# A change to a kernel

A Trainium2 kernel in Tile. Each change is traced through the code before it is run; then its result is given, and at the end why.

## The inputs

From the reference program:

~~~python
D_MODEL = 1024
BATCH = 1
SEQ = 512
DEPTH = 2
A_HEADS = 8
A_HEAD_DIM = 64
A_WIDTH = A_HEADS * A_HEAD_DIM
A_DECAY_LORA = 64
A_ICLR_LORA = 64
A_VRES_LORA = 32
A_GATE_LORA = 128
A_GN_EPS = 64e-5
B_HEADS = 8
B_NOPE_DIM = 64
B_ROPE_DIM = 32
B_V_DIM = 64
B_Q_RANK = 384
B_KV_RANK = 256
B_WIDTH = B_HEADS * B_V_DIM
ROPE_THETA = 10000.0
Q_BLOCK = 128
C_HEADS = 4
C_EXPAND = 128
C_HEAD_DIM = 128
C_FDIM = C_HEADS * C_EXPAND
C_WIDTH = C_HEADS * C_HEAD_DIM
C_CHUNK = 64
C_MIN_FORGET = 1e-6
D_FF = 2816
N_BRANCH = 3
MACARON_WEIGHT = 0.5
NORM_EPS = 1e-6
A_SPLITS = (A_WIDTH, A_WIDTH, A_WIDTH, A_DECAY_LORA, A_ICLR_LORA, A_GATE_LORA)
REST_SPLITS = (B_Q_RANK, B_KV_RANK, B_ROPE_DIM, C_FDIM, C_FDIM, C_WIDTH, C_WIDTH, N_BRANCH * D_MODEL)
A_COLS = sum(A_SPLITS)
N_IN = A_COLS + sum(REST_SPLITS)
kernel_name = 'hybrid_rwkv7_mla_hgrn2_macaron'
~~~

The reference program's inputs, by name, type and shape:

~~~text
x: float32 [1, 512, 1024]
positions: int32 [1, 512]
ffn1_pre_g: float32 [2, 1024]
ffn1_post_g: float32 [2, 1024]
ffn1_w_gate: float32 [2, 1024, 2816]
ffn1_w_up: float32 [2, 1024, 2816]
ffn1_w_down: float32 [2, 2816, 1024]
mix_pre_g: float32 [2, 1024]
mix_post_g: float32 [2, 1024]
w_in: float32 [2, 1024, 7584]
rwkv_mu: float32 [2, 1792]
rwkv_w0: float32 [2, 512]
rwkv_w_up: float32 [2, 64, 512]
rwkv_a0: float32 [2, 512]
rwkv_a_up: float32 [2, 64, 512]
rwkv_g_up: float32 [2, 128, 512]
rwkv_k_k: float32 [2, 512]
rwkv_k_a: float32 [2, 512]
rwkv_r_k: float32 [2, 8, 64]
rwkv_gn_g: float32 [2, 512]
rwkv_gn_b: float32 [2, 512]
rwkv_vres_down: float32 [1, 1024, 32]
rwkv_vres_mu: float32 [1, 32]
rwkv_vres_up: float32 [1, 32, 512]
rwkv_v0: float32 [1, 512]
rwkv_out: float32 [2, 512, 1024]
mla_q_norm_g: float32 [2, 384]
mla_w_uq: float32 [2, 384, 768]
mla_kv_norm_g: float32 [2, 256]
mla_w_ukv: float32 [2, 256, 1024]
mla_out: float32 [2, 512, 1024]
hgrn_lower_bounds: float32 [2, 512]
hgrn_norm_g: float32 [2, 128]
hgrn_out: float32 [2, 512, 1024]
w_o: float32 [2, 1024, 1024]
ffn2_pre_g: float32 [2, 1024]
ffn2_post_g: float32 [2, 1024]
ffn2_w_gate: float32 [2, 1024, 2816]
ffn2_w_up: float32 [2, 1024, 2816]
ffn2_w_down: float32 [2, 2816, 1024]
~~~

## The kernel

This version passes the check below. Parts that the changes do not touch are left out, as marked.

~~~python
from contextlib import ExitStack, contextmanager
import math
from functools import partial
from itertools import chain
import numpy as np
import concourse.bass as bass
import concourse.tile as tile
from concourse import mybir
from concourse._compat import with_exitstack
F32 = mybir.dt.float32
F32R = mybir.dt.float32r
I32 = mybir.dt.int32
AF = mybir.ActivationFunctionType
ALU = mybir.AluOpType
AX = mybir.AxisListType
PSUM = bass.MemoryType.PSUM
DRAM = bass.MemoryType.DRAM
P = 128
D = 1024
T = 512
L = 2
NT = T // P
KD = D // P
FF = 2816
NF = FF // P
EPS = 1e-6
CH = 64
NC = T // CH
GN_EPS = 64e-5
KS = 2.0 ** 10
DECAY = math.exp(-0.5)
VEC = {}
# ... lines 33 to 40 left out
NVEC = _r + 5
CONST = {}
# ... lines 43 to 48 left out
NCONST = _c
BANKS = {"pj": (0, 1), "a": (2, 3, 4), "z": (5,), "n": (6,), "y": (7,), "all": tuple(range(8)),
         "t0": (0, 1), "t1": (2, 3), "t2": (4, 5), "t3": (6, 7)}
PLAIN = 2
PUMP = {
# ... lines 54 to 57 left out
def make_consts():
    c = np.zeros((P, NCONST), np.float32)
    def put(name, a):
        s, n = CONST[name]
        c[:a.shape[0], s:s + n] = a
# ... lines 63 to 65 left out
    put("ident", np.eye(P))
    put("tri", np.where(t < 64, s % 64 < t, s % 64 <= t % 64))
    put("ones64", same64)
    put("ones", np.ones((P, P)))
    put("ident64", (s % 64) == (np.arange(64)[None, :]))
    put("scan", np.broadcast_to((np.arange(256) % 64 != 0), (P, 256)))
    put("base", ((s // 8) == (t // 8)) & (s <= t))
    for h in (16, 8):
# ... lines 74 to 79 left out
    put("freq", np.tile(inv, 8)[:, None])
    put("sign", np.where((i % 64 >= 32) & (i % 64 < 48), -1.0, 1.0)[:, None])
    return c
class Core:
    def __init__(self, ctx, tc, args, consts):
# ... lines 85 to 87 left out
        self.sb = ctx.enter_context(tc.tile_pool(name="sb", bufs=1))
        self.dram = ctx.enter_context(tc.tile_pool(name="scratch", bufs=1, space=DRAM))
        self.banks = ctx.enter_context(tc.tile_pool(name="ps", bufs=1, space=PSUM))
# ... lines 91 to 93 left out
        self.tile([P, 96], "pad0")
        self.cst = self.tile([P, -(-NCONST // 128) * 128], "consts")
        self.nc.sync.dma_start(out=self.cst[:, :P], in_=consts[:, :P])
        self.mhalf = self.tile([P, 1], "mhalf")
        self.gn_eps, self.eps = self.tile([P, 1], "gneps"), self.tile([P, 1], "eps")
        for _ in range(4):
            self.tile([P, 2], "ss", bufs=4), self.tile([P, 1], "rs", bufs=4)
        self.tile([P, 40], "pad1")
        self.nc.gpsimd.memset(self.mhalf, -0.5)
    def name(self, base):
        self.n += 1
        return f"{base}_{self.n}"
    def tile(self, shape, tag, dt=F32, bufs=1):
        return self.sb.tile(list(shape), dt, tag=tag, name=self.name(tag), bufs=bufs)
    def t2(self, dt=F32, shape=(P, T)):
        return self.tile(shape, "t", dt, bufs=7)
    def m4(self, shape, dt=F32):
        return self.tile(shape, "m", dt, bufs=4)
    def slot(self, i, shape=(P, 4, T), dt=F32):
        return self.tile(shape, f"s{i}", dt)
    def psum(self, use, shape=(P, 512)):
        banks = BANKS[use]
        i = self.turn.get(use, 0)
        self.turn[use] = i + 1
        tag = f"b{banks[i % len(banks)]}"
        return self.banks.tile(list(shape), F32, tag=tag, name=self.name(tag))
    def c(self, name, rows=P):
        s, n = CONST[name]
        return self.cst[:rows, s:s + n]
    def vec(self, name, l, j=0, n=1):
        r, k = VEC[name]
        return self.vt[:, r + l * k + j:r + l * k + j + n]
    def setup(self):
# ... lines 127 to 141 left out
        self.vt = self.tile([P, P], "vt")
        ps = self.psum("a", (P, P))
        self.transpose(ps, rows)
        nc.vector.tensor_copy(self.vt, ps)
        nc.gpsimd.memset(self.gn_eps, GN_EPS)
        nc.gpsimd.memset(self.eps, EPS)
        self.ones, self.ones64 = self.tile([P, P], "ones", F32R), self.tile([P, P], "ones64", F32R)
        nc.vector.tensor_copy(self.ones, self.c("ones"))
        nc.vector.tensor_copy(self.ones64, self.c("ones64"))
        r, k = VEC["rwkv_mu"]
        self.omu = self.tile([P, L * k + 1], "omu")
        nc.vector.tensor_scalar(self.omu[:, :L * k], self.vt[:, r:r + L * k], -1.0, 1.0, op0=ALU.mult, op1=ALU.add)
        r, k = VEC["rwkv_vres_mu"]
        nc.vector.tensor_scalar(self.omu[:, L * 14:], self.vt[:, r:r + 1], -1.0, 1.0, op0=ALU.mult, op1=ALU.add)
        r, k = VEC["rwkv_k_k"]
        self.k_k = self.tile([P, L * k], "kk")
        nc.vector.tensor_scalar(self.k_k, self.vt[:, r:r + L * k], KS, None, op0=ALU.mult)
        r, k = VEC["rwkv_k_a"]
        self.oka = self.tile([P, L * k], "oka")
        nc.vector.tensor_scalar(self.oka, self.vt[:, r:r + L * k], -1.0, 1.0, op0=ALU.mult, op1=ALU.add)
    def chunk_sums(self, x):
        for i in range(2):
            c = slice(256 * i, 256 * i + 256)
            self.nc.vector.tensor_tensor_scan(x[:, c], self.c("scan"), x[:, c], 0.0, op0=ALU.mult, op1=ALU.add)
    def transpose(self, out, x):
        self.nc.tensor.transpose(out, x, self.c("ident"))
    def split(self, hi, lo, src):
        self.nc.scalar.copy(hi, src)
        self.nc.vector.tensor_sub(lo, src, hi.bitcast(F32))
    def sums(self, ones, x):
        ps, hi, lo = self.psum("a"), self.t2(F32R), self.t2(F32R)
        self.split(hi, lo, x)
        self.nc.tensor.matmul(ps, ones, hi, start=True, stop=False)
        self.nc.tensor.matmul(ps, ones, lo, start=False, stop=True)
        return ps
    def zeros_after(self, x):
        z = self.tile([P, 1], "z0", bufs=2)
        self.nc.vector.tensor_scalar(z, x[:, 0:1], 0.0, None, op0=ALU.mult)
        return z
    def load(self, src, kc, cols, row0=0, col0=0):
        st = self.tile([P, kc, cols], "ws", bufs=2)
        self.nc.sync.dma_start(out=st, in_=src[row0:row0 + kc * P, col0:col0 + cols].rearrange("(k p) c -> p k c", p=P))
        return st
    def wtiles(self, shape):
        return self.tile(shape, "wh", F32R, bufs=3), self.tile(shape, "wl", F32R, bufs=3)
    def part(self, st, slot=None):
        if slot is None:
            hi, lo = self.wtiles(st.shape)
        else:
            both = self.slot(slot, (P, 2, *st.shape[1:]), F32R)
            hi, lo = both[:, 0], both[:, 1]
        self.split(hi, lo, st)
        return hi, lo
    def columns(self, src, kc, cols, col0=0):
        st = self.load(src, kc, cols, col0=col0)
        for s in range(cols // P):
            yield self.part(st[:, :, s * P:(s + 1) * P])
    def mm3(self, out, whi, wlo, xhi, xlo, start, stop, **kw):
        nc = self.nc
        nc.tensor.matmul(out, whi, xhi, start=start, stop=False, **kw)
        nc.tensor.matmul(out, whi, xlo, start=False, stop=False, **kw)
        nc.tensor.matmul(out, wlo, xhi, start=False, stop=stop, **kw)
    def proj(self, ps, w, xhi, xlo, kc=KD):
        wh, wl = w
        for k in range(kc):
            self.mm3(ps, wh[:, k, :], wl[:, k, :], xhi[:, k, :], xlo[:, k, :], k == 0, k == kc - 1)
    def spill(self, ps, dst):
        f = self.tile(ps.shape, "f", bufs=2)
        self.nc.scalar.copy(f, ps)
        self.nc.sync.dma_start(out=dst, in_=f)
    def bcast_gain(self, g):
        t = self.m4((P, D))
        self.nc.sync.dma_start(out=t, in_=g.rearrange("(o d) -> o d", o=1).broadcast_to([P, D]))
        return t
    def rstd(self, halves, w=1.0, beside=lambda i: None):
        nc = self.nc
        ss, r = self.tile([P, 2], "ss", bufs=4), self.tile([P, 1], "rs", bufs=4)
        for i, x in enumerate(halves):
            nc.scalar.activation(self.t2(), x, AF.Square, scale=1.0 / (32.0 * w), accum_out=ss[:, i:i + 1])
            beside(i)
        nc.gpsimd.tensor_scalar(r, ss[:, 0:1], ss[:, 1:2], EPS / (w * w), op0=ALU.add, op1=ALU.add)
        nc.gpsimd.tensor_tensor(r, r, self.mhalf, op=ALU.pow)
        return r
    HALVES = (slice(0, 512), slice(512, 1024))
    def norm(self, h, g, xn):
        r = self.rstd([h[:, c] for c in self.HALVES])
        for c in self.HALVES:
            self.nc.vector.scalar_tensor_tensor(xn[:, c], h[:, c], r, g[:, c], op0=ALU.mult, op1=ALU.mult)
    def spread(self, xn, t, xhi, xlo):
        for half in range(2):
            pt = self.psum(f"t{t}", (P, 4, P))
            for k in range(4):
                kk = half * 4 + k
                self.transpose(pt[:, k, :], xn[:, kk * P:(kk + 1) * P])
            self.split(xhi[:, half * 4:half * 4 + 4, t * P:(t + 1) * P], xlo[:, half * 4:half * 4 + 4, t * P:(t + 1) * P], pt)
    def postnorm(self, h, y, g, w, yg):
        nc = self.nc
        r = self.rstd(y, w, lambda i: nc.vector.tensor_mul(yg[:, self.HALVES[i]], y[i], g[:, self.HALVES[i]]))
        for c in self.HALVES:
            nc.vector.scalar_tensor_tensor(h[:, c], yg[:, c], r, h[:, c], op0=ALU.mult, op1=ALU.add)
class Rwkv:
    def lora_weights(self, l):
        nc = self.nc
        wa = self.t2()
        nc.sync.dma_start(out=wa[0:64, :], in_=self.a["rwkv_w_up"][l])
        nc.sync.dma_start(out=wa[64:128, :], in_=self.a["rwkv_a_up"][l])
        return wa
    def mix(self, dst, ps, mu, omu):
        nc = self.nc
        nc.scalar.activation(dst, ps, AF.Identity, scale=omu)
        nc.vector.scalar_tensor_tensor(dst[:, 1:], ps[:, :T - 1], mu, dst[:, 1:], op0=ALU.mult, op1=ALU.add)
    def rwkv_proj(self, l, xhi, xlo, vres=None):
        nc = self.nc
        S = self.S = {}
        S["lora"], S["gl"] = self.t2(), self.t2()
        S["r"], S["k"], S["v"] = self.slot(0), self.slot(1), self.slot(2)
        rkv = (S["r"], S["k"], S["v"])
        of = lambda f: [partial(f, p, l) for p in range(4)]
        sq, keys, rs, vs = of(self.prep_k), of(self.prep_keys), of(self.prep_r), of(self.prep_v)
        then = {13: (partial(self.prep_lora, l),), 4: sq[0:1], 5: sq[1:2], 6: sq[2:3], 7: (sq[3], partial(self.prep_norms, l)),
# ... lines 262 to 265 left out
        for c in (6, 2, 3, 0, 1, 4, 5):
            for s, w in enumerate(self.columns(self.a["w_in"][l], KD, 256, col0=c * 256)):
                j = 2 * c + s
                ps = self.psum("pj")
# ... lines 270 to 274 left out
                late = then.get(j, ())
                self.pump("A0", j)
        for f in late:
            f()
        nc.sync.dma_start(out=self.yd, in_=S["v"])
    def prep_lora(self, l):
        nc = self.nc
        S = self.S
# ... lines 283 to 290 left out
        for p in range(4):
            for q, dst, bias in ((slice(0, 64), sw, "rwkv_w0"), (slice(64, 128), a, "rwkv_a0")):
                ps = self.psum("a")
                self.mm3(ps, *(y[q, p * P:(p + 1) * P] for y in w), *(y[q] for y in x), True, True)
                nc.scalar.activation(dst[:, p, :], ps, AF.Sigmoid, bias=self.vec(bias, l, p))
        for p in range(4):
            self.chunk_sums(sw[:, p, :])
    def prep_k(self, p, l):
        nc = self.nc
        S = self.S
        if p == 0:
            S["kk"] = self.slot(7)
            S["k_k"] = lambda p: self.k_k[:, 4 * l + p:4 * l + p + 1]
        sq = self.t2()
        nc.scalar.activation(sq, S["k"][:, p, :], AF.Square, scale=S["k_k"](p))
        ps = self.sums(self.ones64, sq)
        nc.vector.tensor_scalar(S["kk"][:, p, :], ps, 1e-24 * KS * KS, None, op0=ALU.max)
    def prep_norms(self, l):
        nc = self.nc
        S = self.S
        kk = S["kk"]
        nc.scalar.activation(kk, kk, AF.Ln)
        nc.scalar.activation(kk, kk, AF.Exp, scale=-0.5)
        self.DL = self.tile([P, 4, NC], "DL")
        S["AR"] = [self.slot(4 + i, (P, 2, 2, T)) for i in range(2)]
        S["BK"] = [self.slot(8 + i, (P, 2, NT, 4, CH)) for i in range(2)]
    def prep_keys(self, p, l):
        nc = self.nc
        S = self.S
        k, sw, a, kk = S["k"], S["sw"], S["a"], S["kk"]
        ch = lambda x: x.rearrange("p (c x) -> p c x", x=CH)
        tu = lambda x: x.rearrange("p (t u x) -> p t u x", u=2, x=CH)
        nc.vector.scalar_tensor_tensor(kk[:, p, :], k[:, p, :], S["k_k"](p), kk[:, p, :], op0=ALU.mult, op1=ALU.mult)
        al, d = S["AR"][p // 2][:, p % 2, 0], S["AR"][p // 2][:, p % 2, 1]
        bk = S["BK"][p // 2][:, p % 2]
        di = self.t2()
        nc.scalar.activation(d, sw[:, p, :], AF.Exp, scale=-DECAY)
        nc.scalar.activation(di, sw[:, p, :], AF.Exp, scale=DECAY)
        nc.vector.tensor_mul(ch(al)[:, :, 1:], ch(kk[:, p])[:, :, 1:], ch(d)[:, :, :CH - 1])
        nc.scalar.copy(ch(al)[:, :, 0:1], ch(kk[:, p])[:, :, 0:1])
        nc.vector.tensor_mul(kk[:, p], kk[:, p], a[:, p])
        nc.vector.tensor_mul(bk[:, :, 0::3, :], tu(kk[:, p]), tu(di))
        nc.scalar.activation(a[:, p, :], a[:, p, :], AF.Identity, scale=self.vec("rwkv_k_a", l, p), bias=self.oka[:, 4 * l + p:4 * l + p + 1])
        nc.vector.tensor_mul(k[:, p, :], k[:, p, :], a[:, p, :])
        nc.vector.tensor_mul(bk[:, :, 1:3, :], tu(k[:, p]), tu(di))
        nc.gpsimd.tensor_copy(self.DL[:, p], ch(d)[:, :, CH - 1])
    def prep_r(self, p, l):
        nc = self.nc
        S = self.S
        r, k, rho = S["r"], S["k"], S["AR"][p // 2][:, p % 2, 1]
        nc.vector.tensor_mul(rho, r[:, p, :], rho)
        nc.vector.scalar_tensor_tensor(r[:, p, :], r[:, p, :], self.vec("rwkv_r_k", l, p), k[:, p, :], op0=ALU.mult, op1=ALU.mult)
    def prep_v(self, p, l):
        nc = self.nc
        S = self.S
        r, v, vres = S["r"], S["v"], S["vres"]
        if p == 0:
            S["vn"] = self.slot(10, (P, NT, T))
            if vres is not None:
                S["vup"] = self.t2()
                nc.sync.dma_start(out=S["vup"][32:64, :], in_=self.a["rwkv_vres_up"][0])
        if vres is not None:
            ps = self.psum("a")
            nc.tensor.matmul(ps, S["vup"][32:64, p * P:(p + 1) * P], vres[32:64, :], start=True, stop=True)
            sg, vf = self.t2(), self.t2()
            nc.sync.dma_start(out=vf, in_=self.v_first[:, p, :])
            nc.scalar.activation(sg, ps, AF.Sigmoid, bias=self.vec("rwkv_v0", 0, p))
            nc.vector.tensor_sub(vf, vf, v[:, p, :])
            nc.vector.tensor_mul(sg, sg, vf)
            nc.vector.tensor_add(v[:, p, :], v[:, p, :], sg)
        elif l == 0:
            nc.sync.dma_start(out=self.v_first[:, p, :], in_=v[:, p, :])
        vs = self.t2(shape=(P, NT, 2, CH))
        for u in range(2):
            nc.scalar.copy(vs[:, :, 1 - u, :], v[:, p].rearrange("p (t u x) -> p t u x", u=2, x=CH)[:, :, u, :])
        ps = self.psum("a", (P, NT, 2, CH))
        for t in range(NT):
            self.transpose(ps[:, t].rearrange("p e x -> p (e x)"), vs[:, t].rearrange("p u x -> p (u x)"))
        mean = self.tile([P, 2 * NT], "mean", bufs=2)
        nc.vector.tensor_reduce(mean, ps.rearrange("p t e x -> p (t e) x"), axis=AX.X, op=ALU.add)
        nc.vector.scalar_tensor_tensor(S["vn"][:, :, p * P:(p + 1) * P].rearrange("p t (e x) -> p t e x", x=CH),
                                       mean.rearrange("p (t e) -> p t e", e=2).unsqueeze(3).broadcast_to([P, NT, 2, CH]), -1.0 / CH,
                                       ps, op0=ALU.mult, op1=ALU.add)
        ps = self.sums(self.ones64, r[:, p, :])
        nc.vector.tensor_mul(v[:, p, :], v[:, p, :], ps)
    def rwkv_invert(self):
        nc = self.nc
        S = self.S
        GM = S["GM"] = [self.slot(i, (P, 2, NC, P)) for i in (0, 1, 6, 7)]
        ad = self.m4((P, 4, 2, NT, 32))
        mask = self.c("tri").unsqueeze(1).broadcast_to([P, 4, P])
        for p in range(4):
            self.pump("A4", p)
            for i in range(2):
                ps = [self.psum("a", (P, 4, P)) for _ in range(2)]
                for c in range(4):
                    cc = 4 * i + c
                    for e in range(2):
                        q = slice(64 * e, 64 * e + 64)
                        bk = S["BK"][p // 2][q, p % 2].rearrange("p t z x -> p (t z x)")
                        nc.tensor.matmul(ps[e][:, c, :], bk[:, P * cc:P * cc + P], S["AR"][p // 2][q, p % 2, :, cc * CH:(cc + 1) * CH],
                                         start=True, stop=True)
                for e in range(2):
                    nc.vector.tensor_mul(GM[p][:, e, 4 * i:4 * i + 4, :], ps[e], mask)
            for b in range(4):
                q = slice(32 * b, 32 * b + 32)
                nc.scalar.copy(ad[q, p], GM[p][q, :, b // 2::2, 32 * (b % 2):32 * (b % 2) + 32])
        ac = [self.m4((P, 32, 32)) for _ in range(2)]
        nc.vector.transpose(out=ac[0], in_=ad.rearrange("p a e t x -> p x (a e t)"))
        a, tmp = ac
        ti = self.m4((P, 32, 32))
        nc.gpsimd.memset(ti, 0.0)
        nc.gpsimd.memset(ti.rearrange("p s t -> p (s t)")[:, ::33], 1.0)
        for j in range(31):
            if j % 4 == 0:
                self.pump("A9", j // 4)
            n, m = j + 1, 31 - j
            acol = a[:, j + 1:, j].unsqueeze(1).broadcast_to([P, n, m])
            trow = ti[:, :n, j].unsqueeze(2).broadcast_to([P, n, m])
            nc.vector.tensor_mul(tmp[:, :n, :m], acol, trow)
            nc.vector.tensor_sub(ti[:, :n, j + 1:], ti[:, :n, j + 1:], tmp[:, :n, :m])
        td, tu = self.m4((P, 32, 32)), self.m4((P, 32, 32))
        nc.vector.transpose(out=td.rearrange("p n t -> p t n"), in_=ti.rearrange("p s t -> p t s"))
        nc.vector.transpose(out=tu.rearrange("p n s -> p s n"), in_=ti)
        S["tt"] = [self.slot(2, (P, 16, P)), self.slot(3, (P, 16, P))]
        for i in range(2):
            tt = S["tt"][i]
            nc.gpsimd.memset(tt, 0.0)
            for b in range(4):
                q = slice(32 * b, 32 * b + 32)
                nc.scalar.copy(tt[q, :, q], td[q, 16 * i:16 * i + 16, :])
            self.pump("A5", i)
            n21, x = self.psum("a", (P, 16, 32)), self.t2(shape=(P, 16, 32))
            for half in range(2):
                for n in range(16):
                    h, t = 4 * i + n // 4, n % 4
                    for u in range(2):
                        up, dn = slice(64 * u, 64 * u + 32), slice(64 * u + 32, 64 * u + 64)
                        if half == 0:
                            nc.tensor.matmul(n21[dn, n, :], GM[h // 2][up, h % 2, 2 * t + u, 32:64], tu[up, 16 * i + n, :],
                                             start=True, stop=True, tile_position=(64 * u, 64 * u + 32))
                        else:
                            nc.tensor.matmul(n21[up, n, :], x[dn, n, :], tt[dn, n, dn], start=True, stop=True,
                                             tile_position=(64 * u + 32, 64 * u))
                for u in range(2):
                    up, dn = slice(64 * u, 64 * u + 32), slice(64 * u + 32, 64 * u + 64)
                    if half == 0:
                        nc.scalar.copy(x[dn], n21[dn])
                    else:
                        nc.scalar.activation(tt[up, :, dn], n21[up], AF.Copy, scale=-1.0)
        for p in range(4):
            self.pump("A6", p)
            bk = S["BK"][p // 2][:, p % 2].rearrange("p t z x -> p (t z x)")
            tmp = [self.t2() for _ in range(2)]
            for i in range(2):
                dl = self.DL[:, p, 4 * i:4 * i + 4].unsqueeze(2).broadcast_to([P, 4, P])
                nc.vector.tensor_mul(tmp[i].rearrange("p (c x) -> p c x", x=P), bk[:, 512 * i:512 * i + 512].rearrange("p (c x) -> p c x", x=P), dl)
            for i in range(2):
                ps = self.psum("a", (P, 4, P))
                for c in range(4):
                    self.transpose(ps[:, c, :], tmp[i][:, c * P:(c + 1) * P])
                nc.scalar.copy(bk[:, 512 * i:512 * i + 512].rearrange("p (c x) -> p c x", x=P), ps)
    def rwkv_scan(self, l):
        nc = self.nc
        S = self.S
        GM, vn = S["GM"], S["vn"]
        U = [slice(0, 64), slice(64, 128)]
        al = lambda p: S["AR"][p // 2][:, p % 2, 0]
        rho = lambda p: S["AR"][p // 2][:, p % 2, 1]
        bk = lambda p, c: S["BK"][p // 2][:, p % 2].rearrange("p t (u z) x -> p (t u) (z x)", u=2)[:, c]
        gv = [self.m4((P, 2, 2, NT, CH)) for _ in range(2)]
        for p in range(4):
            self.pump("A7", p)
            ps = self.psum("a", (P, 2, NT, CH))
            for e in range(2):
                h = 2 * p + e
                for t in range(NT):
                    for u in range(2):
                        nc.tensor.matmul(ps[U[u], e, t, :], GM[p][U[1 - u], e, 2 * t + u, 0:64], vn[U[1 - u], t, 64 * h:64 * h + 64], start=True, stop=True)
            nc.scalar.copy(gv[p // 2][:, p % 2], ps)
        for c in range(NC):
            self.pump("A8", c)
            t, u = c // 2, c % 2
            ck = slice(c * CH, (c + 1) * CH)
            zv = self.t2(shape=(P, 4, 2, CH))
            nc.scalar.copy(zv[U[1 - u]], vn[U[1 - u], t].rearrange("p (h e x) -> p h e x", e=2, x=CH))
            if c == 0:
                rhs = lambda p, e: gv[p // 2][U[0], p % 2, e, 0, :]
            else:
                r = self.t2(shape=(P, 4, 2, CH))
                ps = [self.psum("a", (P, 4, CH)) for _ in range(2)]
                for p in range(4):
                    for e in range(2):
                        nc.tensor.matmul(ps[e][U[u], p, :], al(p)[U[e], ck], st[U[e], 0, p, :], start=True, stop=True)
                for i in range(2):
                    for e in range(2):
                        nc.vector.tensor_add(r[U[u], 2 * i:2 * i + 2, e, :], ps[e][U[u], 2 * i:2 * i + 2, :], gv[i][U[u], :, e, t, :])
                rhs = lambda p, e: r[U[u], p, e, :]
            z = self.psum("z", (P, 4, 2, CH))
            for p in range(4):
                for e in range(2):
                    h = 2 * p + e
                    nc.tensor.matmul(z[U[u], p, e, :], S["tt"][h // 4][U[u], (h % 4) * 4 + t, U[u]], rhs(p, e), start=True, stop=True)
            nc.scalar.activation(zv[U[u]], z[U[u]], AF.Copy, scale=-1.0)
            y = self.psum("y", (P, 4, CH))
            if c < NC - 1:
                ns = self.psum("n", (P, 4, CH))
                for p in range(4):
                    for e in range(2):
                        nc.tensor.matmul(ns[U[e], p, :], bk(p, c)[:, 64 * e:64 * e + 64], zv[:, p, e, :], start=True, stop=True)
                new = self.t2(shape=(P, 2, 4, CH))
                if c == 0:
                    nc.vector.tensor_copy(new[:, 0], ns)
                else:
                    nc.vector.tensor_add(new[:, 0], ns, st[:, 1])
                if c < NC - 2:
                    nc.vector.tensor_mul(new[:, 1], new[:, 0], self.DL[:, :, c + 1:c + 2].broadcast_to([P, 4, CH]))
            for p in range(4):
                for e in range(2):
                    nc.tensor.matmul(y[U[e], p, :], zv[:, p, e, :], GM[p][:, e, c, 64:], start=p == 0, stop=c == 0 and p == 3)
            if c:
                for p in range(4):
                    for e in range(2):
                        nc.tensor.matmul(y[U[e], p, :], st[U[e], 0, p, :], rho(p)[U[e], ck], start=False, stop=p == 3)
            for i in range(2):
                nc.scalar.copy(S["AR"][i][:, :, 1, ck], y[:, 2 * i:2 * i + 2, :])
            if c < NC - 1:
                st = new
        return [rho(p) for p in range(4)]
    def rwkv_post(self, l, ps, ys, gup):
        nc = self.nc
        sqs = []
        for p, ysb in zip(ps, ys):
            sq = self.t2()
            nc.scalar.activation(sq, ysb, AF.Square)
            var = self.sums(self.ones64, sq)
            nc.scalar.activation(sq, var, AF.Ln, bias=self.gn_eps, scale=1.0 / CH)
            sqs.append(sq)
        zero = self.zeros_after(sq)
        for p, ysb, sq in zip(ps, ys, sqs):
            bv = self.t2()
            nc.sync.dma_start(out=bv, in_=self.yd[:, p, :])
            nc.scalar.activation(sq, sq, AF.Exp, scale=-0.5, bias=zero)
            nc.vector.scalar_tensor_tensor(ysb, ysb, self.vec("rwkv_gn_g", l, p), sq, op0=ALU.mult, op1=ALU.mult)
            nc.vector.scalar_tensor_tensor(bv, ysb, self.vec("rwkv_gn_b", l, p), bv, op0=ALU.add, op1=ALU.add)
            g = self.psum("a")
            nc.tensor.matmul(g, gup[:, p * P:(p + 1) * P], self.S["gl"], start=True, stop=True)
            nc.vector.tensor_mul(bv, g, bv)
            nc.sync.dma_start(out=self.yd[:, p, :], in_=bv)
    def rwkv(self, l):
        self.rwkv_invert()
        gup = self.m4((P, T))
        self.nc.sync.dma_start(out=gup, in_=self.a["rwkv_g_up"][l])
        self.rwkv_post(l, range(4), self.rwkv_scan(l), gup)
class Hgrn:
    def hgrn_bounds(self):
        nc = self.nc
        x = [self.vec("hgrn_lower_bounds", l, 0, 4) for l in range(L)]
        e = [self.tile([P, 4], f"lbe{l}") for l in range(L)]
        m = self.tile([P, 4], "lbm")
        nc.vector.tensor_max(m, x[0], x[1])
        for l in range(L):
            nc.vector.tensor_sub(e[l], x[l], m)
            nc.scalar.activation(e[l], e[l], AF.Exp)
        nc.vector.tensor_add(m, e[0], e[1])
# ... lines 556 to 559 left out
        run = self.tile([P, 4], "lbr")
        nc.vector.tensor_copy(run, e[0])
        for l in range(L):
            if l:
                nc.vector.tensor_add(run, run, e[l])
            lb, olb = self.tile([P, 4], f"lb{l}"), self.tile([P, 4], f"olb{l}")
            nc.vector.tensor_sub(lb, run, e[0])
            nc.vector.tensor_scalar(olb, lb, -1.0, 1.0, op0=ALU.mult, op1=ALU.add)
            self.lb.append(lb)
            self.olb.append(olb)
    def hgrn_values(self, l, xhi, xlo):
# ... lines 571 to 576 left out
        for i, t in ((0, 0), (0, 1), (1, 0), (0, 2), (1, 1), (1, 2), (0, 3), (1, 3)):
            ps = self.psum("pj", (P, 256))
            tk = slice(t * P, (t + 1) * P)
            for k in range(KD):
                wh, wl = ws[i][k // 4]
# ... lines 582 to 585 left out
    def hgrn_proj(self, l):
        for c in (0, 1, 2, 3, 6, 7):
            for s, w in enumerate(self.columns(self.a["w_in"][l], KD, 256, col0=2464 + 256 * c)):
                ps = self.psum("pj")
                self.proj(ps, w, self.xhi, self.xlo)
                self.spill(ps, self.cd[c // 2][:, 2 * (c % 2) + s, :])
                yield
    def hgrn(self, l):
        nc = self.nc
        q, f, vn = self.slot(0), self.slot(1), self.slot(3, (P, NT, T))
        for dst, i in ((q, 0), (f, 1), (vn, 2)):
            nc.sync.dma_start(out=dst, in_=self.cd[i])
        k, b = self.slot(4), f
# ... lines 599 to 607 left out
        for h in range(4):
            nc.vector.tensor_scalar(k[:, h, :], k[:, h, :], self.olb[l][:, h:h + 1], None, op0=ALU.mult)
            nc.vector.tensor_scalar(f[:, h, :], f[:, h, :], self.olb[l][:, h:h + 1], self.lb[l][:, h:h + 1], op0=ALU.mult, op1=ALU.add)
        nc.vector.tensor_scalar(f, f, 1e-6, None, op0=ALU.max)
        norms = self.mla_norms(l)
        nc.scalar.activation(f, f, AF.Ln)
        next(norms)
        for h in range(4):
            self.chunk_sums(f[:, h, :])
        blk = lambda a, n: a.rearrange("p h (c x) -> p (h c) x", x=n)
        acc = self.slot(2, (P, 4, NT, P))
        U = [slice(0, 64), slice(64, 128)]
        def scores(lhs, rhs, mask):
            mk = self.c(mask).bitcast(I32)
            for h in range(4):
                ps = self.psum("a", (P, NT, CH))
                for t in range(NT):
                    for u in range(2):
                        tk = slice(t * P + u * CH, t * P + u * CH + CH)
                        nc.tensor.matmul(ps[U[u], t, :], lhs[:, h, tk], rhs[:, h, tk], start=True, stop=True)
                for u in range(2):
                    nc.vector.copy_predicated(acc[U[u], h, :, U[u]], mk[U[u], U[u]].unsqueeze(1).broadcast_to([CH, NT, CH]), ps[U[u]])
        nc.gpsimd.memset(acc, 0.0)
        xq, xk = self.slot(5), self.slot(7)
        ref = blk(b, 8)[:, :, 3:4].broadcast_to([P, T // 2, 8])
        nc.vector.tensor_sub(blk(xq, 8), blk(b, 8), ref)
        nc.scalar.activation(xk, xq, AF.Exp, scale=-1.0)
# ... lines 635 to 638 left out
        scores(xk, xq, "base")
        for i, n in enumerate((32, 16, 8)):
            xs = self.slot((8, 5, 7)[i])
            m = 4 * T // (2 * n)
            ref = blk(b, 2 * n)[:, :, n - 1:n].broadcast_to([P, m, n])
            lo = lambda a: blk(a, 2 * n)[:, :, :n]
            up = lambda a: blk(a, 2 * n)[:, :, n:]
            nc.vector.tensor_sub(lo(xs), ref, lo(b))
            nc.vector.tensor_sub(up(xs), up(b), ref)
            nc.scalar.activation(xs, xs, AF.Exp)
            nc.vector.tensor_mul(lo(xs), lo(xs), lo(k))
            nc.vector.tensor_mul(up(xs), up(xs), up(q))
            self.pump("C0")
            if n < 32:
                scores(xs, xs, f"lv{n}")
                continue
            for h in range(4):
                ps = self.psum("a", (P, NT, 32))
                for t in range(NT):
                    for u in (0, 64):
                        s = t * P + u
                        nc.tensor.matmul(ps[u:u + 32, t, :], xs[:, h, s:s + 32], xs[:, h, s + 32:s + 64], start=True, stop=True, tile_position=(0, u))
                for u in (0, 64):
                    nc.vector.tensor_copy(acc[u:u + 32, h, :, u + 32:u + 64], ps[u:u + 32])
        self.pump("C1")
        kx, qx = self.slot(8), self.slot(5)
        last = blk(b, CH)[:, :, CH - 1:CH]
        nc.vector.tensor_sub(blk(kx, CH), last.broadcast_to([P, 4 * NC, CH]), blk(b, CH))
        nc.scalar.activation(kx, kx, AF.Exp)
        nc.vector.tensor_mul(kx, kx, k)
# ... lines 669 to 671 left out
        for h in range(4):
            ps = self.psum("a", (P, NT, P))
            for t in range(NT):
                self.transpose(ps[:, t, :], kx[:, h, t * P:(t + 1) * P])
            nc.scalar.copy(kn[:, h], ps)
        st = [self.slot(4, (P, 2, NC, P)), self.slot(8, (P, 2, NC, P))]
        state = lambda h, c: st[h // 2][:, h % 2, c, :]
        for t in range(NT):
            self.pump("C2", 2 * t)
            cs = (2 * t, 2 * t + 1) if t < NT - 1 else (2 * t,)
            pss = [self.psum("n" if c % 2 else "z", (P, 4, P)) for c in cs]
            for h in range(4):
                for c, ps in zip(cs, pss):
                    r = slice(64 * (c % 2), 64 * (c % 2) + 64)
                    nc.tensor.matmul(ps[:, h], kn[r, h, t, :], vn[r, t, h * P:(h + 1) * P], start=True, stop=True)
            for c, ps in zip(cs, pss):
                for h in range(4):
                    if c == 0:
                        nc.vector.tensor_copy(state(h, 1), ps[:, h])
                    else:
                        e = b[:, h, c * CH + CH - 1:(c + 1) * CH]
                        nc.vector.scalar_tensor_tensor(state(h, c + 1), state(h, c), e, ps[:, h], op0=ALU.mult, op1=ALU.add)
        y, rs = self.slot(9), []
        for h in range(4):
            self.pump("C3", h)
            o = self.psum("y" if h % 2 else "n")
            for t in range(NT):
                nc.tensor.matmul(o[:, t * P:(t + 1) * P], vn[:, t, h * P:(h + 1) * P], acc[:, h, t, :], start=True, stop=False)
                for c in (2 * t, 2 * t + 1):
                    if c:
                        nc.tensor.matmul(o[:, c * CH:(c + 1) * CH], state(h, c), qx[:, h, c * CH:(c + 1) * CH], start=False, stop=c % 2 == 1)
            nc.scalar.copy(y[:, h, :], o)
            sq = self.t2()
            nc.scalar.activation(sq, o, AF.Square, scale=P ** -0.5)
# ... lines 706 to 709 left out
        for h in range(4):
            nc.scalar.activation(rs[h], rs[h], AF.Exp, scale=-0.5, bias=zero)
            nc.vector.tensor_mul(g[:, h, :], g[:, h, :], rs[h])
            nc.vector.scalar_tensor_tensor(y[:, h, :], y[:, h, :], self.vec("hgrn_norm_g", l), g[:, h, :], op0=ALU.mult, op1=ALU.mult)
        return y
def parts(c, bits):
    out = []
    for b in bits:
        e = math.floor(math.log2(abs(c))) + 1
        q = 2.0 ** (e - b)
        v = math.floor(c / q) * q
        out.append(v)
        c -= v
    return out + [c]
class Mla:
    def rope_table(self):
        nc = self.nc
        R = slice(0, 128)
# ... lines 728 to 731 left out
        x2, n2, lo2, pi = b2[:, 0, :], b2[:, 1, :], b3[:, 0, :], b3[:, 1, :].bitcast(I32)
        nc.sync.dma_start(out=pi, in_=self.a["positions"].broadcast_to([P, T]))
        v.tensor_copy(x, pi)
        v.tensor_scalar(x, x, self.c("freq")[R], None, op0=ALU.mult)
        M = 12582912.0
        def nearest(n, x, period):
            v.tensor_scalar(n, x, 1.0 / period, M, op0=ALU.mult, op1=ALU.add)
            v.tensor_scalar(n, n, M, None, op0=ALU.subtract)
        def less(x, n, c):
            v.scalar_tensor_tensor(x, n, -c, x, op0=ALU.mult, op1=ALU.add)
        tau = 2 * math.pi
        def reduce(x, n, lo):
            p1, p2, p3 = parts(tau * 2 ** 11, (12, 12))
            nearest(n, x, tau * 2 ** 11)
            less(x, n, p1)
            less(x, n, p2)
            less(lo, n, p3)
            p1, p2, p3 = parts(tau, (12, 12))
            nearest(n, x, tau)
            less(x, n, p1)
            less(x, n, p2)
            less(lo, n, p3)
        p1, p2, p3 = parts(tau * 2 ** 21, (16, 16))
        nearest(n, x, tau * 2 ** 21)
        less(x, n, p1)
        v.tensor_scalar(x2, n, -p2, None, op0=ALU.mult)
        v.tensor_scalar(lo, n, -p3, None, op0=ALU.mult)
        reduce(x, n, lo)
        reduce(x2, n2, lo)
# ... lines 761 to 765 left out
        v.tensor_scalar(x, x, 3.1415925, -3.1415925, op0=ALU.min, op1=ALU.max)
        for C in (slice(0, 32), slice(64, 96)):
            v.scalar_tensor_tensor(b[C, 1, :], b[C, 0, :], -1.0, b[C, 0, :], op0=ALU.mult, op1=ALU.max)
            v.tensor_scalar(b[C, 0, :], b[C, 1, :], -1.0, math.pi / 2, op0=ALU.mult, op1=ALU.add)
        self.rope = self.tile([P, T], "rope")
        nc.scalar.activation(self.rope, x, AF.Sin, scale=self.c("sign"))
        bf = mybir.dt.bfloat16
        self.ident16, self.causal16 = self.tile([P, P], "ident16", bf), self.tile([P, P], "causal16", bf)
        v.tensor_copy(self.ident16, self.c("ident"))
        v.tensor_copy(self.causal16, self.c("causal"))
    def kr_proj(self, l, xhi, xlo, vdown=None):
        nc = self.nc
        st = self.tile([P, KD, 64], "ws", bufs=2)
        rows = lambda a: a.rearrange("(k p) c -> p k c", p=P)
        nc.sync.dma_start(out=st[:, :, 0:32], in_=rows(self.a["w_in"][l][:, 2432:2464]))
        nc.sync.dma_start(out=st[:, :, 32:64], in_=rows(vdown if vdown is not None else self.a["w_in"][l][:, 2432:2464]))
# ... lines 782 to 784 left out
        ps = self.psum("pj")
        self.proj(ps, (hi, lo), xhi, xlo)
        vres = None
        if vdown is not None:
            vres = self.t2()
            q = slice(32, 64)
            self.mix(vres[q], ps[q], self.vec("rwkv_vres_mu", 0)[q], self.omu[q, L * 14:])
        m = self.t2()
        nc.vector.tensor_mul(m[64:], ps[64:], self.rope[64:])
        ps = self.psum("a")
        nc.tensor.matmul(ps, self.c("fold")[64:], m[64:], start=True, stop=True)
        self.kr = self.tile([P, T], "kr")
        nc.scalar.copy(self.kr, ps)
        return vres
    def mla_proj(self, l):
        for i in range(3):
            for s, w in enumerate(self.columns(self.a["w_in"][l], KD, 256 if i < 2 else P, col0=1792 + 256 * i)):
                ps = self.psum("pj")
                self.proj(ps, w, self.xhi, self.xlo)
                self.spill(ps, self.bd[:, 2 * i + s, :])
                yield
    def mla_norms(self, l):
# ... lines 807 to 825 left out
        for r, (x, g) in zip(rs, groups):
            nc.scalar.activation(r, r, AF.Exp, scale=-0.5)
            for i in range(len(x)):
                nc.vector.scalar_tensor_tensor(x[i], x[i], self.vec(g, l, i), r, op0=ALU.mult, op1=ALU.mult)
        yield
    def mla(self, l):
# ... lines 832 to 838 left out
        vn = self.slot(5, (P, NT, T))
        N = [slice(0, 64), slice(64, 128)]
        for g in range(4):
            self.pump("B0", g)
            st = self.tile([P, 3, 2, 96], "ws", bufs=2)
# ... lines 844 to 876 left out
        for h in range(8):
# ... lines 878 to 883 left out
            mx = self.tile([P, NT], "mx", bufs=2)
            sm = self.tile([P, NT], "sm", bufs=2)
# ... lines 886 to 915 left out
    def __init__(self, make):
        self.make = make
    def __missing__(self, i):
        self[i] = self.make(i)
        return self[i]
class Trunk(Rwkv, Hgrn, Mla, Core):
    def gate_up(self, l, n, chunk):
# ... lines 923 to 945 left out
        for c in range(1, FF // 256):
# ... lines 947 to 955 left out
            else:
                if c == PLAIN:
                    A = self.token_sums()
# ... lines 959 to 963 left out
    def token_sums(self):
        nc = self.nc
        U = (slice(0, 256), slice(256, 512))
        at = lambda i, j: (self.xhi[:, 4 * j:4 * j + 4, U[i]], self.xlo[:, 4 * j:4 * j + 4, U[i]])
        whole = lambda hi, lo: (hi.bitcast(F32), lo.bitcast(F32))
        S = {"A11": at(0, 0), "A12": at(0, 1), "A22": at(1, 1)}
# ... lines 970 to 976 left out
        def put(name, i, x):
            both = self.slot(i, (P, 2, 4, 256), F32R)
            self.split(both[:, 0], both[:, 1], x)
            S[name] = both[:, 0], both[:, 1]
# ... lines 981 to 989 left out
    def seven(self, S, g, u, dst):
# ... lines 991 to 993 left out
        ps = [self.psum("all", (P, 2, 256)) for _ in range(3)]
        started = set()
        def product(i, w, x):
            wh, wl = self.part(w)
            xh, xl = S[x]
            for s in range(2):
                f = slice(s * P, (s + 1) * P)
                for k in range(4):
                    self.mm3(ps[i][:, s], wh[:, k, f], wl[:, k, f], xh[:, k], xl[:, k], i not in started, s == 1 and k == 3,
                             skip_group_check=True)
                    started.add(i)
        def keep(i):
            x = self.t2(shape=(P, 2, 256))
            nc.scalar.copy(x, ps[i])
            return x
# ... lines 1009 to 1031 left out
    def rows(self, acc, half, t, w, x, first, last):
        (wh, wl), (hh, hl) = w, x
        tk, cl = slice(t * P, (t + 1) * P), slice(half * 512, half * 512 + 512)
        self.mm3(acc[half], hh[:, tk], hl[:, tk], wh[:, cl], wl[:, cl], first, last)
# ... lines 1036 to 1050 left out
        after = []
# ... lines 1052 to 1058 left out
        self.after = after
    def catch_up(self):
        if self.after:
            self.after.pop(0)()
    def hs(self, t):
        return self.h[t // 2][:, t % 2, :]
    def between(self, t, y, g, w, gn, then=lambda t: None):
        xn = self.m4((P, D))
        self.postnorm(self.hs(t), y, g, w, xn)
        then(t)
        self.norm(self.hs(t), gn, xn)
        return lambda: self.spread(xn, t, self.xhi, self.xlo)
# ... lines 1071 to 1073 left out
        def chunk(hid, j, n):
            if n < 0:
                hh, hl = self.t2(F32R), self.t2(F32R)
            else:
                if n % 2 == 0:
                    late.append(self.slot(6 + n // 2, dt=F32R))
                hh, hl = late[-1][:, 2 * (n % 2)], late[-1][:, 2 * (n % 2) + 1]
            self.split(hh, hl, hid[j // 4][:, j % 4, :])
            return hh, hl
# ... lines 1083 to 1088 left out
        def done(t, y):
            if last:
                xn = self.m4((P, D))
                self.postnorm(self.hs(t), y, g, 0.5, xn)
                for c in (slice(0, 512), slice(512, 1024)):
                    nc.sync.dma_start(out=self.out[t * P:(t + 1) * P, c], in_=self.hs(t)[:, c])
                return lambda: None
            return self.between(t, y, g, 0.5, gn, (lambda t: nc.sync.dma_start(out=self.hd[t], in_=self.hs(t))) if n == 1 else (lambda t: None))
        self.down(NF, self.a[f"ffn{n}_w_down"][l], lambda j, n: chunk(hid, j, n) if j else self.begun, (0, 1, 2, 5), done)
    def gates(self, l):
        for j in range(3):
            for d in range(0, KD, 2):
                for s, w in enumerate(self.columns(self.a["w_in"][l], KD, 256, col0=4512 + j * D + d * P)):
                    ps = self.psum("pj")
                    self.proj(ps, w, self.xhi, self.xlo)
                    self.spill(ps, self.gd[j][:, d + s, :])
                    yield
    def fill_to(self, total):
        while self.filled < total:
            next(self.fill)
            self.filled += 1
    def pump(self, place, i=0):
        n = PUMP[place]
        self.fill_to(min(self.filled + (n if isinstance(n, int) else n[i % len(n)]), 41))
# ... lines 1113 to 1165 left out
    def run(self, out):
# ... lines 1167 to 1169 left out
        self.hd = self.dram.tile([NT, P, D], F32, name="hd")
        self.yd = self.dram.tile([P, 4, T], F32, name="yd")
        self.bd = self.dram.tile([P, 5, T], F32, name="bd")
        self.cd = [self.dram.tile([P, 4, T], F32, name=f"cd{i}") for i in range(4)]
        self.gd = [self.dram.tile([P, KD, T], F32, name=f"gd{j}") for j in range(3)]
        self.v_first = self.dram.tile([P, 4, T], F32, name="vfirst")
        self.xhi = self.tile([P, KD, T], "xhi", F32R)
        self.xlo = self.tile([P, KD, T], "xlo", F32R)
        x = lambda t: nc.sync.dma_start(out=self.hs(t), in_=self.a["x"][0][t * P:(t + 1) * P, :])
        x(0)
        self.first = [self.tile([P, KD, 256], "ws", bufs=2)]
# ... lines 1181 to 1192 left out
        self.after = []
# ... lines 1194 to 1198 left out
def kernel_body(ctx: ExitStack, tc: tile.TileContext, args, consts: bass.AP, out: bass.AP):
    Trunk(ctx, tc, args, consts).run(out)
def kernel(**inputs):
# ... lines 1202 to 1205 left out
    args = {k: nc.dram_tensor(f"in_{k}_dram", a.shape, mybir.dt.from_np(a.dtype), kind="ExternalInput").ap()
            for k, a in ((k, arrays[f"in_{k}_dram"]) for k in inputs)}
    arrays["consts_dram"] = make_consts()
    consts = nc.dram_tensor("consts_dram", (P, NCONST), F32, kind="ExternalInput").ap()
    out = nc.dram_tensor("out_0_dram", (T, D), F32, kind="ExternalOutput").ap()
# ... lines 1211 to 1215 left out
~~~

## The check

Each version is built for the chip and then run in the instruction-level simulator with its race detector on. The run must end, and the outputs must be finite and agree with the reference within bounds. A version can fail by a data race, a semaphore race, a deadlock, NaN or inf, wrong values, a read of memory that it has not written, or a refusal by the build. The simulator fills memory that was never written with NaN and refuses most reads of bytes that still belong to an earlier tile. Tile gives a tile its slot at its first write; tiles of one tag take their slots in the order in which the code first writes them, while other ready work may be reordered; a deadlock over slots is found when the kernel is built.

## Change 1, to the kernel above

~~~diff
--- before.py
+++ after.py
@@ -376,36 +376,55 @@
     def rwkv_invert(self):
         nc = self.nc
         S = self.S
-        GM = S["GM"] = [self.slot(i, (P, 2, NC, P)) for i in (0, 1, 6, 7)]
+        GA, GR = S["GA"], S["GR"] = [[self.slot(i) for i in x] for x in ((0, 1), (6, 7))]
+        U = [slice(0, 64), slice(64, 128)]
+        by8 = lambda x: x.rearrange("p (c x) -> p c x", x=CH)
+        alpha = S["alpha"] = lambda z, h: GA[h // 4][:, 2 * z + h % 2].rearrange("p (k t x) -> p k t x", k=2, x=CH)[:, h // 2 % 2]
         ad = self.m4((P, 4, 2, NT, 32))
-        mask = self.c("tri").unsqueeze(1).broadcast_to([P, 4, P])
-        for p in range(4):
-            self.pump("A4", p)
-            for i in range(2):
-                ps = [self.psum("a", (P, 4, P)) for _ in range(2)]
-                for c in range(4):
-                    cc = 4 * i + c
+        mask = [self.c("tri")[:, o].unsqueeze(1).broadcast_to([P, NC, CH]) for o in U]
+        def product(out, p, e, c, z, i):
+            bk = S["BK"][p // 2][U[e], p % 2].rearrange("p t z x -> p (t z) x")
+            nc.tensor.matmul(out[U[z]], bk[:, 2 * c + z, :], S["AR"][p // 2][U[e], p % 2, i, c * CH:(c + 1) * CH], start=True, stop=True)
+        def alphas(i, y):
+            ps = [self.psum("a", (P, 2, NT, CH)) for _ in range(2)]
+            for k in range(2):
+                for c in range(NC):
                     for e in range(2):
-                        q = slice(64 * e, 64 * e + 64)
-                        bk = S["BK"][p // 2][q, p % 2].rearrange("p t z x -> p (t z x)")
-                        nc.tensor.matmul(ps[e][:, c, :], bk[:, P * cc:P * cc + P], S["AR"][p // 2][q, p % 2, :, cc * CH:(cc + 1) * CH],
-                                         start=True, stop=True)
-                for e in range(2):
-                    nc.vector.tensor_mul(GM[p][:, e, 4 * i:4 * i + 4, :], ps[e], mask)
-            for b in range(4):
-                q = slice(32 * b, 32 * b + 32)
-                nc.scalar.copy(ad[q, p], GM[p][q, :, b // 2::2, 32 * (b % 2):32 * (b % 2) + 32])
+                        product(ps[e][:, k, c // 2, :], 2 * i + k, e, c, (c + y) % 2, 0)
+            return [x.rearrange("p k t x -> p (k t) x") for x in ps]
+        for i in range(2):
+            self.pump("A4", i)
+            ps = alphas(i, 0)
+            for e in range(2):
+                nc.vector.tensor_mul(by8(GA[i][:, e]), ps[e], mask[0])
+                for b in range(4):
+                    q = slice(32 * b, 32 * b + 32)
+                    nc.scalar.copy(ad[q, 2 * i:2 * i + 2, e], GA[i][:, e].rearrange("p (k t x) -> p k t x", k=2, x=CH)[q, :, :, 32 * (b % 2):32 * (b % 2) + 32])
         ac = [self.m4((P, 32, 32)) for _ in range(2)]
-        nc.vector.transpose(out=ac[0], in_=ad.rearrange("p a e t x -> p x (a e t)"))
+        nc.vector.transpose(out=ac[0].rearrange("p s t -> p t s"), in_=ad.rearrange("p a e t x -> p x (a e t)"))
         a, tmp = ac
         ti = self.m4((P, 32, 32))
         nc.gpsimd.memset(ti, 0.0)
         nc.gpsimd.memset(ti.rearrange("p s t -> p (s t)")[:, ::33], 1.0)
+        def finish(out, ps, mk):
+            nc.scalar.copy(by8(out), ps)
+            nc.gpsimd.tensor_tensor(by8(out), by8(out), mk, op=ALU.mult)
+        for i in range(2):
+            for e, ps in enumerate(alphas(i, 1)):
+                finish(GA[i][:, 2 + e], ps, mask[0])
+        for p in range(4):
+            ps = [self.psum("a", (P, NC, CH)) for _ in range(2)]
+            for c in range(NC):
+                for z in range(2):
+                    for e in range(2):
+                        product(ps[e][:, c, :], p, e, c, z, 1)
+            for e in range(2):
+                finish(GR[p // 2][:, 2 * (p % 2) + e], ps[e], mask[1])
         for j in range(31):
             if j % 4 == 0:
                 self.pump("A9", j // 4)
             n, m = j + 1, 31 - j
-            acol = a[:, j + 1:, j].unsqueeze(1).broadcast_to([P, n, m])
+            acol = a[:, j, j + 1:].unsqueeze(1).broadcast_to([P, n, m])
             trow = ti[:, :n, j].unsqueeze(2).broadcast_to([P, n, m])
             nc.vector.tensor_mul(tmp[:, :n, :m], acol, trow)
             nc.vector.tensor_sub(ti[:, :n, j + 1:], ti[:, :n, j + 1:], tmp[:, :n, :m])
@@ -427,7 +446,7 @@
                     for u in range(2):
                         up, dn = slice(64 * u, 64 * u + 32), slice(64 * u + 32, 64 * u + 64)
                         if half == 0:
-                            nc.tensor.matmul(n21[dn, n, :], GM[h // 2][up, h % 2, 2 * t + u, 32:64], tu[up, 16 * i + n, :],
+                            nc.tensor.matmul(n21[dn, n, :], alpha(0, h)[up, t, 32:64], tu[up, 16 * i + n, :],
                                              start=True, stop=True, tile_position=(64 * u, 64 * u + 32))
                         else:
                             nc.tensor.matmul(n21[up, n, :], x[dn, n, :], tt[dn, n, dn], start=True, stop=True,
@@ -453,7 +472,8 @@
     def rwkv_scan(self, l):
         nc = self.nc
         S = self.S
-        GM, vn = S["GM"], S["vn"]
+        vn = S["vn"]
+        gr = lambda p, e, c: S["GR"][p // 2][:, 2 * (p % 2) + e, c * CH:(c + 1) * CH]
         U = [slice(0, 64), slice(64, 128)]
         al = lambda p: S["AR"][p // 2][:, p % 2, 0]
         rho = lambda p: S["AR"][p // 2][:, p % 2, 1]
@@ -466,7 +486,7 @@
                 h = 2 * p + e
                 for t in range(NT):
                     for u in range(2):
-                        nc.tensor.matmul(ps[U[u], e, t, :], GM[p][U[1 - u], e, 2 * t + u, 0:64], vn[U[1 - u], t, 64 * h:64 * h + 64], start=True, stop=True)
+                        nc.tensor.matmul(ps[U[u], e, t, :], S["alpha"](1, h)[U[1 - u], t, :], vn[U[1 - u], t, 64 * h:64 * h + 64], start=True, stop=True)
             nc.scalar.copy(gv[p // 2][:, p % 2], ps)
         for c in range(NC):
             self.pump("A8", c)
@@ -507,7 +527,7 @@
                     nc.vector.tensor_mul(new[:, 1], new[:, 0], self.DL[:, :, c + 1:c + 2].broadcast_to([P, 4, CH]))
             for p in range(4):
                 for e in range(2):
-                    nc.tensor.matmul(y[U[e], p, :], zv[:, p, e, :], GM[p][:, e, c, 64:], start=p == 0, stop=c == 0 and p == 3)
+                    nc.tensor.matmul(y[U[e], p, :], zv[:, p, e, :], gr(p, e, c), start=p == 0, stop=c == 0 and p == 3)
             if c:
                 for p in range(4):
                     for e in range(2):
~~~

### Trace

1. Hunks in order.
- Hunk 1a: `GM` becomes `GA` (tags s0, s1) and `GR` (s6, s7), each (128, 4, 512) fp32. `product` is a new 64×64 matmul. `alphas(i, 0)` uses "a" banks 2, 3, 4 with a DVE mask; the copies into `ad` are re-indexed.
- Hunk 1b: the DVE transpose writes `ac[0]` through a permuted view; `acol` swaps its indices.
- Hunk 1c: `finish` (ACT copy out of PSUM, Pool multiply) fills `GA[i][:, 2 + e]` and `GR` before the `j` loop.
- Hunk 2: the `n21` matmul reads `alpha(0, h)`.
- Hunks 3 to 5: the `gv` matmul reads `alpha(1, h)`; the `y` matmul reads `gr(p, e, c)`.

2. What the old `GM` held. `bk[:, :, 0::3, :]` gets kk·a·di and `bk[:, :, 1:3, :]` gets k·di, so per t the four 64-blocks are b(u=0), k(u=0), k(u=1), b(u=1). For chunk cc, `bk[:, P*cc:P*cc+P]` is blocks 2cc and 2cc+1: [b, k] for even chunks, [k, b] for odd. Output rows U[z] came from block 2cc+z, columns 0:64 from al and 64:128 from rho. The new `product` takes `bk[:, 2 * c + z, :]` into `out[U[z]]` against `AR[.., i, chunk c]`. That is the same 64×64 quarter: rows U[z], column half i. Indices run to 2·7+1 = 15 of 16 blocks.

3. Does `alphas` pick the right quarter? With y=0, z = c%2: c=0 gives block 0 (b), c=1 block 3 (b), c=7 block 15 (b of u=1, t=3). Output sits at rows U[c%2], `[k, c//2]`. With y=1, z = (c+1)%2: c=0 gives block 1 (k) in rows U[1], c=1 gives block 2 (k) in rows U[0]. Chunks 2t and 2t+1 fill both halves of column group t, so all 128 × 512 elements of each `ps[e]` are written before the read.

4. `alpha(z, h)` with h = 2p+e, p = 2i+k: `h // 4` = i, `h % 2` = e, `h // 2 % 2` = k. For h=6: i=1, e=0, k=1, p=3. The plane `2*z + e` matches the writes `GA[i][:, e]` and `GA[i][:, 2 + e]`.
- `n21`: old rows `up` (inside U[u]) of chunk 2t+u, columns 32:64. New `alpha(0,h)[up, t, 32:64]` holds chunk 2t+u in rows U[u]. Equal.
- `gv`: old rows U[1−u] of chunk 2t+u, columns 0:64. In `alpha(1,h)`, rows U[z] hold the chunk with (c+1)%2 = z, so z = 1−u gives c = 2t+u. Equal.
- `y`: `GR[p//2][:, 2*(p%2)+e]` viewed by8 holds chunk c at columns 64c:64c+64, both z halves written, and `gr` reads that range.

5. Masks. `tri` is `s % 64 < t` for t<64 and `s % 64 <= t % 64` otherwise, s being the row. `mask[0]` = columns 0:64 (strict) goes on both al products; `mask[1]` = columns 64:128 (inclusive) goes on rho. It depends on s%64 only, so the row half holding a chunk does not matter. Shapes agree at (128, 8, 64).

6. `ad` and the transpose. Old: `ad[q, p]` took chunks `b // 2::2`, that is 2t + b//2, rows q inside U[b//2]. New: rows q of `GA[i][:, e]` hold chunk 2t + b//2, shape (32, 2, 4, 32) into `ad[q, 2i:2i+2, e]`. Loops over i, e, b cover all of `ad`. The transpose input is unchanged. The output view "p t s" puts old element a[s, t'] at new a[t', s], so old `a[:, j+1:, j]` equals new `a[:, j, j+1:]`. At j=0 this is row 0, columns 1:32; at j=30, row 30, column 31. The length m = 31−j holds. The output view is a 3-D strided fp32 SBUF pattern with partitions in dim 0 only.

7. PSUM flags. Every `product` has start=True, stop=True. The Trainium skill, page "PSUM — Partial Sum Buffer", states that a starting matmul clears written-bits and not data, so 16 single matmuls in one bank keep each other's results.

8. Row tiles in one bank? That page states that different row tiles must not write one bank at once. The row tile comes from the operands' partitions `U[e]`, and the output is `ps[e]`. Each bank therefore receives one row tile, and z only selects the column tile. The two `ps` tiles are consecutive turns over three banks, e.g. b2/b3, then b4/b2, then b3/b4, so they are always distinct. Reuse of a bank across e follows the release of the earlier tile, after its DVE or ACT read.

9. Slot cycles? Each pair needs two banks out of three; the earlier tile on a bank is read by instructions traced earlier (for the tiles of these loops, a `tensor_mul` or an ACT copy). `GA` and `GR` take the same four tags as `GM`, at the same 8 KiB per partition, and their first writes wait on readers in the `prep_` functions, all traced earlier. The "m" tag keeps its order: `ad`, `ac[0]`, the `ti` memset and `tmp` as before, four tiles for four slots. `BK` is overwritten only in the "A6" loop, after every `product` has been traced; Tile orders that write after the reads. No cycle forms.

10. `finish` operands. ACT reads fp32 PSUM and writes SBUF. `nc.gpsimd.tensor_tensor` touches only `out` and `cst`, both SBUF, all 128 partitions, with a stride-0 middle dimension on the mask. Its Pool neighbours are the `ti` and `tt` memsets and other `finish` multiplies on disjoint planes; each core stays on its own 16 partitions. The copy, the multiply and the later PE read are tile dependencies, and Tile emits the semaphores. The Trainium skill, page "SBUF — State Buffer", states that a DVE op with two SBUF inputs and a Pool op reading SBUF block each other for an instruction, which costs time only. In the `j` loop both DVE inputs start at partition 0, so the quadrant hang has no first instruction.

11. Pumping. "A4" is now called for i = 0, 1 instead of 0..3, so fewer fill steps may run there. `PUMP` and `mixers` are left out. The printed `fill_to` works on a running count capped at 41, so steps are deferred and not dropped, and `rwkv` reads none of `bd`, `cd`, `gd`.

12. Weighing. Every consumer receives the same quarter product with the same mask, every read region is written first, and no space grows. The riskiest new access is the interleaved PE writing from row tiles `U[0]` and `U[1]`, closed by the output `ps[e]` with `ps = [self.psum("a", ...) for _ in range(2)]`. Residual risks are a builder refusal of the strided transpose output or the Pool broadcast operand, and the shifted pumping. The forecast is a pass.

Verdict before the run: it passes the check (chance of passing: 86 in 100).

### Result

The version passed the check. It also gave the right result on a Trainium2 chip.

## Why change 1 passed

A near version failed with a data race:

~~~text
PsumBankConflict: PSUM bank conflict (core 0): PE WRITE(b3_670_4725) and the earlier PE WRITE(b3_670_4725) both use PSUM bank 3, partitions 0-31, and nothing orders them: the earlier instruction is PE instruction #3106 and engine PE is only synchronized with PE instructions through #3081. PSUM collision: two Tensor Engine matmuls from different row tiles (stationary operands at SBUF partitions 0 and 64, tiling mode 64x64) write the same PSUM bank quadrant (partitions 0-63 and 0-63) without ordering. The PE array runs different row tiles of one tiling mode concurrently; on trn2 this is NRT error 1004 (PSUM_COLLISION) at 4 or more fp32 columns per matmul and silently wrong sums at 1-2 columns. [cut]
~~~

From that version to this one (the hunks that bear on the fault; 5 others are left out):

~~~diff
--- before.py
+++ after.py
@@ -386,14 +386,19 @@
             bk = S["BK"][p // 2][U[e], p % 2].rearrange("p t z x -> p (t z) x")
             nc.tensor.matmul(out[U[z]], bk[:, 2 * c + z, :], S["AR"][p // 2][U[e], p % 2, i, c * CH:(c + 1) * CH], start=True, stop=True)
-        for p in range(4):
-            self.pump("A4", p)
-            ps = self.psum("a", (P, 2, NT, CH))
-            for c in range(NC):
-                for e in range(2):
-                    product(ps[:, e, c // 2, :], p, e, c, c % 2, 0)
-            nc.vector.tensor_mul(by8(G[p][:, 0]), ps.rearrange("p e t x -> p (e t) x"), mask[0])
-            for b in range(4):
-                q = slice(32 * b, 32 * b + 32)
-                nc.scalar.copy(ad[q, p], alpha(G[p][:, 0])[q, :, :, 32 * (b % 2):32 * (b % 2) + 32])
+        def alphas(i, y):
+            ps = [self.psum("a", (P, 2, NT, CH)) for _ in range(2)]
+            for k in range(2):
+                for c in range(NC):
+                    for e in range(2):
+                        product(ps[e][:, k, c // 2, :], 2 * i + k, e, c, (c + y) % 2, 0)
+            return [x.rearrange("p k t x -> p (k t) x") for x in ps]
+        for i in range(2):
+            self.pump("A4", i)
+            ps = alphas(i, 0)
+            for e in range(2):
+                nc.vector.tensor_mul(by8(GA[i][:, e]), ps[e], mask[0])
+                for b in range(4):
+                    q = slice(32 * b, 32 * b + 32)
+                    nc.scalar.copy(ad[q, 2 * i:2 * i + 2, e], GA[i][:, e].rearrange("p (k t x) -> p k t x", k=2, x=CH)[q, :, :, 32 * (b % 2):32 * (b % 2) + 32])
         ac = [self.m4((P, 32, 32)) for _ in range(2)]
         nc.vector.transpose(out=ac[0].rearrange("p s t -> p t s"), in_=ad.rearrange("p a e t x -> p x (a e t)"))
@@ -402,13 +407,11 @@
         nc.gpsimd.memset(ti, 0.0)
         nc.gpsimd.memset(ti.rearrange("p s t -> p (s t)")[:, ::33], 1.0)
-        def finish(p, i, ps):
-            nc.scalar.copy(by8(G[p][:, i]), ps)
-            nc.gpsimd.tensor_tensor(by8(G[p][:, i]), by8(G[p][:, i]), mask[i > 1], op=ALU.mult)
+        def finish(out, ps, mk):
+            nc.scalar.copy(by8(out), ps)
+            nc.gpsimd.tensor_tensor(by8(out), by8(out), mk, op=ALU.mult)
+        for i in range(2):
+            for e, ps in enumerate(alphas(i, 1)):
+                finish(GA[i][:, 2 + e], ps, mask[0])
         for p in range(4):
-            ps = self.psum("a", (P, 2, NT, CH))
-            for c in range(NC):
-                for e in range(2):
-                    product(ps[:, e, c // 2, :], p, e, c, 1 - c % 2, 0)
-            finish(p, 1, ps.rearrange("p e t x -> p (e t) x"))
             ps = [self.psum("a", (P, NC, CH)) for _ in range(2)]
             for c in range(NC):
~~~

The version holds because each PSUM tile in `rwkv_invert`'s new products is written from one row tile only, and a bank passes to a later tile only after the earlier tile has been read. `product` reads both operands at partitions `U[e]`, so e sets the row tile (0 or 64), while `out[U[z]]` sets only the column tile. The rule is in the Trainium skill, page "PSUM — Partial Sum Buffer": different row tiles may not write one bank at the same time, and software must keep them apart. The message states the same rule per bank quadrant.

The near version put both heads in one tile, `ps = self.psum("a", (P, 2, NT, CH))`, and wrote `product(ps[:, e, c // 2, :], p, e, c, c % 2, 0)`. At c=0 both e=0 and e=1 have z=0, so operands at partitions 0 and 64 write partitions 0-63 of one bank back to back. That matches the message: one tile, `b3_670_4725`, tiling 64x64, partitions 0-63 twice. The pair is likely in the first loop; the message does not name the line.

Here `alphas` allocates `[self.psum("a", (P, 2, NT, CH)) for _ in range(2)]` and writes `ps[e][:, k, c // 2, :]`. The bank's two halves are now indexed by k, which leaves the operand partitions unchanged. Two consecutive turns over banks 2, 3, 4 never coincide. The old code and the rho loop use the same `ps[e]` split.

The trace in hindsight. The forecast was right. Step 8 decided it: the row tile follows `U[e]`, the output is `ps[e]`, and the two tiles take different banks; step 12 ranked that access as the riskiest, and it is the one the near version broke. Step 9 rested partly on left-out lines, since slot 6's use in the `prep_` functions is not printed. Step 11 rested on the unprinted `PUMP` and `mixers` when it called fill steps "deferred and not dropped". The passing build and the correct chip result settle the three doubts of step 12 for these inputs: the strided transpose output, the Pool broadcast operand and the shifted pumping.

To carry over. When a change packs several 64-row matmuls into one PSUM tile, list each matmul's operand start partition against its output bank and output partitions. Where nothing orders matmuls of one tiling mode, an index that moves their operands between partitions 0 and 64 must also select a separate PSUM bank, or at least other output partitions as u does in the `gv` matmul, not a column range on the same partitions of one bank.
